# A change to a kernel

A Trainium2 kernel in Tile. Each change is traced through the code before it is run; then its result is given, and at the end why.

## The inputs

From the reference program:

~~~python
D_MODEL = 1024
BATCH = 1
SEQ = 256
DEPTH = 4
GRID_W = 64
CTX_LEN = 256
F32 = jnp.float32
NORM_EPS = 1e-6
NEG_INF = -1e30
A_WIDTH = D_MODEL // 2
A_HEAD_DIM = 64
A_HEADS = A_WIDTH // A_HEAD_DIM
A_DECAY_LORA = 64
A_ICLR_LORA = 64
A_GATE_LORA = 128
A_GN_EPS = 64e-5
A_COLS = 3 * A_WIDTH + A_DECAY_LORA + A_ICLR_LORA + A_GATE_LORA
A_SPLITS = [A_WIDTH, 2 * A_WIDTH, 3 * A_WIDTH, 3 * A_WIDTH + A_DECAY_LORA, 3 * A_WIDTH + A_DECAY_LORA + A_ICLR_LORA]
B_WIDTH = D_MODEL // 2
B_HEAD_DIM = 64
B_HEADS = B_WIDTH // B_HEAD_DIM
NA_ROWS = 8
NA_COLS = 16
NA_QBLOCK = 16
NA_KCOLS = 32
B_COLS = 3 * B_WIDTH
C_WIDTH = D_MODEL // 2
C_HEAD_DIM = 128
C_HEADS = C_WIDTH // C_HEAD_DIM
C_CONV = 5
C_CHUNK = 64
C_COLS = 4 * C_WIDTH + 4 * C_HEADS
D_WIDTH = D_MODEL // 2
D_GROUP = 16
D_GROUPS = D_WIDTH // D_GROUP
D_STATE = 64
EVEN_COLS = A_COLS + B_COLS
ODD_COLS = C_COLS + D_WIDTH
FFN_HIDDEN = -(-8 * D_MODEL // (3 * 256)) * 256
_first_inputs = setup_inputs
~~~

The reference program's inputs, by name, type and shape:

~~~text
x: float32 [1, 256, 1024]
c: float32 [1, 1024]
ctx: float32 [1, 256, 1024]
c_ctx: float32 [1024]
mod_w: float32 [4, 1024, 6144]
mod_b: float32 [4, 6144]
norm_mix: float32 [4, 1024]
norm_ffn: float32 [4, 1024]
w_in_even: float32 [2, 1024, 3328]
w_in_odd: float32 [2, 1024, 2576]
w_out: float32 [4, 1024, 1024]
a_mu: float32 [2, 1792]
a_w0: float32 [2, 2, 512]
a_w2: float32 [2, 2, 64, 512]
a_a0: float32 [2, 2, 512]
a_a2: float32 [2, 2, 64, 512]
a_g2: float32 [2, 128, 512]
a_kk: float32 [2, 512]
a_ka: float32 [2, 512]
a_rk: float32 [2, 8, 64]
a_lnx_g: float32 [2, 512]
a_lnx_b: float32 [2, 512]
b_rpb: float32 [2, 8, 15, 31]
c_conv: float32 [2, 5, 1536]
c_alog: float32 [2, 2, 4]
c_dtb: float32 [2, 2, 4]
c_onorm: float32 [2, 128]
d_are: float32 [2, 2, 32, 64]
d_aim: float32 [2, 2, 32, 64]
d_logdt: float32 [2, 2, 32]
d_bre: float32 [2, 32, 64, 16]
d_bim: float32 [2, 32, 64, 16]
d_cre: float32 [2, 32, 16, 64]
d_cim: float32 [2, 32, 16, 64]
d_d: float32 [2, 512]
d_glu: float32 [2, 512, 512]
f_gate: float32 [4, 1024, 2816]
f_up: float32 [4, 1024, 2816]
f_down: float32 [4, 2816, 1024]
final_norm: float32 [1024]
~~~

## The kernel

This version passes the check below. Parts that the changes do not touch are left out, as marked.

~~~python
import math
from contextlib import ExitStack
from itertools import chain
import numpy as np
import concourse.bass as bass
import concourse.tile as tile
from concourse import mybir
import concourse._compat as _compat
def _quiet(msg, *args, **kwargs):
    pass
_compat.warn_once_per_call_stack = _quiet
_compat.log.warn_once_per_call_stack = _quiet
# ... lines 13 to 18 left out
PSUM = bass.MemoryType.PSUM
D = 1024
T = 256
NT = 512
# ... lines 23 to 36 left out
class Net:
# ... lines 38 to 54 left out
    def load_consts(self, name, pool):
        nc = self.nc
        off, n = CONST_OFF[name]
        t = pool.tile([128, n], F32, name="cst_" + name)
        nc.sync.dma_start(t, self.a["k_" + name])
        for part, (o, w) in off.items():
# ... lines 61 to 63 left out
    def pm(self, shape=(128, 512)):
        return self.psm.tile(list(shape), F32, name="m")
# ... lines 66 to 101 left out
    def mod_units(self, l):
# ... lines 103 to 111 left out
        for u in range(24):
            p = self.pg()
            for k in range(KT):
# ... lines 115 to 118 left out
                nc.tensor.matmul(p[c:c + 32, :256], self.cnd[:, k, :], wt[:, k % 4, :], start=k < 4, stop=k >= 4,
                                 skip_group_check=True)
            row = self.tmp.tile([128, 256], F32, name="mrow")
            nc.scalar.copy(row, p[:, :256])
            for j in range(2):
                nc.tensor.matmul(p[:, 256 + 2 * j:258 + 2 * j], row[:, j * 128:(j + 1) * 128], self.sel,
                                 start=True, stop=True, skip_group_check=True)
# ... lines 126 to 128 left out
    def unit(self, src, kt, cols):
# ... lines 130 to 138 left out
        nc.vector.tensor_tensor(wl[:, :n], w[:, :n], wh[:, :n].bitcast(F32), op=ALU.subtract)
        return view(wh), view(wl)
    def mm3(self, out, pairs, start=True, stop=True):
        nc = self.nc
        n = len(pairs)
        for i, (ah, al, bh, bl) in enumerate(pairs):
# ... lines 145 to 167 left out
    def gemm_tok(self, W, c0, cols, xh, xl, done):
        nc = self.nc
        for u0 in range(c0, c0 + cols, 256):
# ... lines 171 to 173 left out
            for k0 in range(0, KT, ku):
                wh, wl = self.unit(W[:, k0:k0 + ku, u0:u0 + n], ku, n)
                for kk in range(ku):
                    k = k0 + kk
                    for t in range(4):
                        o = ps[t // 2][:, t % 2, :n]
                        tk = slice(t * 128, (t + 1) * 128)
                        nc.tensor.matmul(o, xh[:, k, tk], wh[:, kk, :], start=k == 0 and t % 2 == 0, stop=False,
                                         skip_group_check=True)
                        nc.tensor.matmul(o, xh[:, k, tk], wl[:, kk, :], start=False, stop=False, skip_group_check=True)
                        nc.tensor.matmul(o, xl[:, k, tk], wh[:, kk, :], start=False, stop=k == KT - 1,
                                         skip_group_check=True)
# ... lines 186 to 203 left out
    def split(self, y, oh, ol):
        self.nc.scalar.copy(oh, y)
        self.nc.vector.tensor_tensor(ol, y, oh.bitcast(F32), op=ALU.subtract)
    def rstd_bcast(self, tok, name="rstd"):
# ... lines 208 to 211 left out
        for k in range(KT):
            sq = self.tmp.tile([128, NT], F32, name="sq")[:, :n]
            nc.scalar.activation(sq, self.hT[:, k, tok], AF.Square)
            for t in range(nt):
                nc.tensor.matmul(ss[:, t:t + 1], sq[:, t * 128:(t + 1) * 128], self.ones[:, 0:1],
                                 start=k == 0 and t == 0, stop=k == KT - 1, skip_group_check=True)
# ... lines 218 to 227 left out
    def norm_mod(self, l, g, which, tok):
# ... lines 229 to 237 left out
        for k in range(KT):
            t = self.tmp.tile([128, NT], F32, name="nt")
            for s, half in HALF:
# ... lines 241 to 245 left out
                nc.scalar.activation(nh[:, k, half], t[:, half], AF.Identity, bias=b)
                nc.vector.scalar_tensor_tensor(nl[:, k, half], t[:, half], b, nh[:, k, half].bitcast(F32),
                                               op0=ALU.add, op1=ALU.subtract)
# ... lines 249 to 267 left out
    def ffn(self, l, tok, fp, step):
# ... lines 269 to 275 left out
        for nb in (6, 6, 6, 4):
            gh = fp.tile([128, 6, NT], F32R, name="gh", bufs=2)
            gl = fp.tile([128, 6, NT], F32R, name="gl", bufs=2)
            for u in range(nb // 2):
# ... lines 280 to 284 left out
                def up(m, p):
# ... lines 286 to 289 left out
                    nc.vector.tensor_tensor(gl[:, i, tok], s, gh[:, i, tok].bitcast(F32), op=ALU.subtract)
# ... lines 291 to 294 left out
            self.gemm(Wd[:, b0:b0 + nb, :], nb, 0, D, gh, gl, tok, lambda k, p: self.add_h(l, 40, k, p, tok))
# ... lines 296 to 311 left out
def base_consts():
    c = {}
    c["ident"] = np.eye(128, dtype=np.float32)
    c["ones"] = np.ones((128, 128), np.float32)
    c["mhalf"] = np.full((128, 8), -0.5, np.float32)
# ... lines 317 to 323 left out
CONST_OFF, CONST_ARR = {}, {}
def add_consts(name, parts):
    off, o = {}, 0
    for k, v in parts.items():
        off[k] = (o, v.shape[1])
        o += v.shape[1]
    CONST_OFF[name] = (off, o)
# ... lines 331 to 336 left out
def rwkv_consts():
# ... lines 338 to 344 left out
    hi = np.zeros((128, 2), np.float32)
    hi[:64, 0] = 1
    hi[64:, 1] = 1
    c["hind"] = hi
    m = np.ones((128, 512), np.float32)
# ... lines 350 to 352 left out
class Rwkv:
# ... lines 354 to 391 left out
    def shifted(self, key, cols):
# ... lines 393 to 397 left out
        for c, dst, src in ((0, slice(1, 518), slice(0, 517)), (1, slice(0, 517), slice(1, 518)),
                            (2, slice(66, 261), slice(1, 196)), (2, slice(261, 517), slice(260, 516)),
                            (3, slice(1, 196), slice(66, 261)), (3, slice(261, 517), slice(262, 518))):
            nc.sync.dma_start(sh[c::4, :n, dst], pd[:n, c::4, src].rearrange("n p t -> p n t"))
        for i, c in enumerate(cols):
            d = self.n.tmp.tile([128, NT], F32, name="nt")
            for x, y, z in ((p[:, i, :256].rearrange("p (r w) -> p r w", w=64), rows(sh[:, i, :]),
                             d[:, :256].rearrange("p (r w) -> p r w", w=64)),
                            (p[:, i, 256:], sh[:, i, 261:517], d[:, 256:])):
                nc.vector.tensor_tensor(z, y, x, op=ALU.subtract)
# ... lines 408 to 419 left out
    def tok_sums(self, prod, out):
        for t in range(4):
            self.nc.tensor.matmul(out[:, 2 * t:2 * t + 2], prod[:, t * 128:(t + 1) * 128], self.n.hind,
                                  start=True, stop=True, skip_group_check=True)
# ... lines 424 to 429 left out
    def transp(self, src, dst):
        ps = self.n.pm()
        for t in range(4):
            self.nc.tensor.transpose(ps[:, t * 128:(t + 1) * 128], src[:, t * 128:(t + 1) * 128], self.n.ident)
        self.nc.scalar.copy(dst, ps.rearrange("p (t c) -> p t c", t=4))
# ... lines 435 to 449 left out
        ps = n.pm()
# ... lines 451 to 463 left out
    def front(self, hp, d, S):
# ... lines 465 to 474 left out
        nc.scalar.activation(lw, pw, AF.Tanh, bias=self.w0h[:, i:i + 1], scale=0.5)
# ... lines 476 to 480 left out
        nc.scalar.activation(eG, G, AF.Exp)
        en = G
        nc.scalar.activation(en, G, AF.Exp, scale=-1.0)
# ... lines 484 to 486 left out
        nc.scalar.activation(ta, pa, AF.Tanh, bias=self.a0h[:, i:i + 1], scale=0.5)
# ... lines 488 to 494 left out
        lo, hi, ed = (slice(0, 63), slice(1, 64), 0) if d == 0 else (slice(1, 64), slice(0, 63), 63)
        kkc, eGc = ch(kk), ch(eG)
        nc.vector.scalar_tensor_tensor(oa[:, :, hi], kkc[:, :, hi], -1.0, eGc[:, :, lo], op0=ALU.mult, op1=ALU.mult)
# ... lines 498 to 512 left out
        for h in range(2):
            hs = slice(64 * h, 64 * h + 64)
            for tp in range(2):
                pg = n.pm((128, 2, 4, 64))
                for tq in range(2):
                    for b in range(2):
                        for c2 in range(2):
                            o = (2 * tp + tq) * 128 + c2 * 64
                            tk = slice(o, o + 64)
                            nc.tensor.matmul(pg[64 * c2:64 * c2 + 64, tq, 2 * b:2 * b + 2, :], bk[hs, b, tk],
                                             X["ar"][hs, :, tk], start=True, stop=True, skip_group_check=True)
                for j, (o, w) in enumerate(((X["gm"][:, 2 * tp:2 * tp + 2, h, 0:2], 0), (ak[:, 2 * tp:2 * tp + 2, h], 2),
# ... lines 525 to 539 left out
        ps = n.pm((128, 4, 128))
        for t in range(4):
            for h in range(2):
                for c2 in range(2):
                    cs = slice(64 * c2, 64 * c2 + 64)
                    nc.tensor.matmul(ps[cs, t, 64 * h:64 * h + 64], ak[cs, t, h, :], V[cs, t, 64 * h:64 * h + 64],
                                     start=True, stop=True, skip_group_check=True)
# ... lines 547 to 555 left out
    def back(self, hp, d, S):
# ... lines 557 to 560 left out
        if 1:
# ... lines 562 to 567 left out
            for tp in range(2):
                ps = n.pm((128, 2, 2, 128))
                for t in (2 * tp, 2 * tp + 1):
                    for h in range(2):
                        hs = slice(64 * h, 64 * h + 64)
                        for c2 in range(2):
                            cs = slice(64 * c2, 64 * c2 + 64)
                            nc.tensor.matmul(ps[cs, t % 2, :, hs], Y[cs, 2 * t + h, :], AV[cs, t, :, hs],
                                             start=True, stop=True, skip_group_check=True)
# ... lines 577 to 581 left out
            for t in range(4):
                for c2, h, cs, hs in quads:
                    nc.tensor.matmul(ps2[c2][hs, t, :], WU[cs, t, 0, hs], BK[cs, 0, t, hs], start=True, stop=True,
                                     skip_group_check=True)
# ... lines 586 to 589 left out
            for t in range(4):
                for c2, h, cs, hs in quads:
                    nc.tensor.matmul(ps2[c2][hs, t, :], BK[cs, 0, t, hs], WU[cs, t, 1, hs], start=True, stop=False,
                                     skip_group_check=True)
                    nc.tensor.matmul(ps2[c2][hs, t, :], BK[cs, 1, t, hs], V[cs, t, hs], start=False, stop=True,
                                     skip_group_check=True)
# ... lines 596 to 601 left out
            for t in range(4):
                for c2, h, cs, hs in quads:
                    nc.tensor.matmul(ps2[c2][hs, t, :], WU[cs, t, 0, hs], gm[cs, t, h, 1, :],
                                     start=True, stop=True, skip_group_check=True)
# ... lines 606 to 608 left out
            for t in range(4):
                for h in range(2):
                    hs = slice(64 * h, 64 * h + 64)
                    for i in range(2):
                        for c2 in range(2):
                            cs = slice(64 * c2, 64 * c2 + 64)
                            nc.tensor.matmul(pO[cs, t, hs], gm[cs, t, h, 1 + i, :], WU[cs, t, 1, hs] if i == 0 else V[cs, t, hs],
                                             start=d == 0 and t == 0 and h == 0 and i == 0, stop=False, skip_group_check=True)
            order = [4, 5, 6, 7, 0, 1, 2, 3] if d == 0 else [7, 6, 5, 4, 3, 2, 1, 0]
            st = B[:, order[0] // 2, order[0] % 2, :]
            for j, c in enumerate(order):
# ... lines 620 to 628 left out
                nc.tensor.matmul(pO[cs, t, :], RW[:, t, c2, :], wide, start=False, stop=d == 1, skip_group_check=True)
# ... lines 630 to 632 left out
                for h in range(2):
                    hs = slice(64 * h, 64 * h + 64)
                    nc.tensor.matmul(ps[hs], Phi[hs, t, c2, :], st[hs], start=True, stop=True, skip_group_check=True)
                st = pl.tile([128, 64], F32, name="st", bufs=4)
                nc.vector.scalar_tensor_tensor(st, ps, X["D"][:, c:c + 1], B[:, t, c2, :], op0=ALU.mult, op1=ALU.add)
    def readout(self, hp, S, yt):
# ... lines 639 to 646 left out
        nc.vector.tensor_tensor(c, o, b8(mean), op=ALU.subtract)
# ... lines 648 to 660 left out
        nc.scalar.activation(y, pt, AF.Identity, scale=self.lg[:, hp:hp + 1], bias=self.lb[:, hp:hp + 1])
# ... lines 662 to 692 left out
def merge_blocks(n, Y, N, nm, w):
# ... lines 694 to 699 left out
    ps = n.pm((128, 8, 64))
    for m in range(nm):
        for a, c in blk:
            h = slice(a.start, a.start + 16)
            nc.tensor.matmul(ps[a, m, :16], N[m][h, c:c + 32], X[h, m, :16], start=True, stop=True,
                             tile_position=(a.start, a.start), skip_group_check=True)
    nc.scalar.activation(R[:, :, :16], ps[:, :nm, :16], AF.Copy, scale=n.odd16)
    for m in range(nm):
        for a, c in blk:
            nc.tensor.matmul(ps[a.start:a.start + 16, m, 32:48], R[a, m, :16], Y[a, m, c + 16:c + 32], start=True, stop=True,
                             tile_position=(a.start, a.start), skip_group_check=True)
    for k, (a, c) in enumerate(blk):
# ... lines 712 to 715 left out
    ps = n.pm((128, 8, 64))
    for m in range(nm):
        for (a, c), (b, e) in ((blk[0], blk[1]), (blk[2], blk[3])):
            nc.tensor.matmul(ps[b, m, :32], N[m][a, e:e + 32], X[a, m, :], start=True, stop=True,
                             tile_position=(a.start, b.start), skip_group_check=True)
    for b, e in blk[1::2]:
        nc.scalar.copy(R[b], ps[b, :nm, :32])
    for m in range(nm):
        for (a, c), (b, e) in ((blk[0], blk[1]), (blk[2], blk[3])):
            nc.tensor.matmul(ps[a, m, 32:64], R[b, m, :], Y[b, m, e:e + 32], start=True, stop=True,
                             tile_position=(b.start, a.start), skip_group_check=True)
# ... lines 727 to 736 left out
class Na:
# ... lines 738 to 741 left out
        self.qk = [net.dram.tile([2, 128, NT], F32, name=f"qkd{hp}") for hp in range(4)]
        self.vd = net.dram.tile([4, 128, 512], F32, name="vd")
    def project_qk(self, hp, i, nh, nl):
        nc, n = self.nc, self.n
        def done(m, ps):
            ev = n.gp.tile([128, NT], F32, name="ev", bufs=2)
            nc.scalar.activation(ev, ps, AF.Copy, scale=(0.125, 1.0)[i])
            nc.sync.dma_start(self.qk[hp][i], ev)
        n.gemm(self.W, KT, self.c0 + 512 * i + 128 * hp, 128, nh, nl, slice(0, NT), done)
    def project_v(self, half, nh, nl):
        nc, n = self.nc, self.n
        def done(t, c, w, ps):
            ev = n.gp.tile([128, 256], F32, name="evv", bufs=2)
            nc.scalar.copy(ev, ps)
            nc.sync.dma_start(self.vd[t, :, 256 * half:256 * half + 256], ev)
        n.gemm_tok(self.W, self.c0 + 1024 + 256 * half, 256, nh, nl, done)
    def start(self, pool):
        self.p = pool
        self.n.load_consts("na", pool)
        self.V = pool.tile([128, 4, 512], F32, name="naV")
        self.nc.sync.dma_start(self.V, self.vd.rearrange("t p c -> p t c"))
    def bias(self, h):
        nc, n = self.nc, self.n
        B = self.p.tile([128, 2, 4, 64], F32, name="naB", bufs=2)
        r = self.a["b_rpb"]
        for qr in range(4):
            o = r.offset + (self.e * 8 + h) * 465 + (7 - qr) * 31 - 48
            src = bass.AP(tensor=r.tensor, offset=o, ap=[[1, 64], [31, 4], [1, 64]])
            nc.sync.dma_start(B[64 * (qr % 2):64 * (qr % 2) + 64, qr // 2], src)
        nc.gpsimd.tensor_tensor(B.rearrange("p q r k -> p (q r) k"), B.rearrange("p q r k -> p (q r) k"),
                                n.nmask[:, None, :].to_broadcast([128, 8, 64]), op=ALU.add)
        return B
    def heads(self, hp, yt):
        nc, n = self.nc, self.n
        qk = self.p.tile([128, 2, NT], F32, name="naqk", bufs=2)
        nc.sync.dma_start(qk, self.qk[hp].rearrange("i p t -> p i t"))
        y = yt.tile()
        for h in range(2):
            hs = slice(64 * h, 64 * h + 64)
            B = self.bias(2 * hp + h)
            PT = self.p.tile([128, 4, 256], F32, name="naPT", bufs=2)
            PTc = self.p.tile([128, 2, 256], F32, name="naPTc", bufs=2)
            for qt in range(4):
                lat = qt < 2
                k0 = 0 if lat else 256
                ps = n.pg()
                nc.tensor.matmul(ps[:, k0:], qk[hs, 0, qt * 128:(qt + 1) * 128], qk[hs, 1, k0:], start=True,
                                 stop=not lat)
                if lat:
                    nc.tensor.matmul(ps[:, :256], n.ident, B[:, qt, :, ::-1], start=False, stop=True)
                P = self.p.tile([128, 512], F32, name="naP", bufs=4)
                mx = n.tmp.tile([128, 1], F32, name="mx", bufs=4)
                nc.vector.tensor_reduce(mx, ps[:, k0:], axis=AX.X, op=ALU.max, negate=True)
                sm = n.tmp.tile([128, 1], F32, name="sm", bufs=4)
                nc.scalar.activation(P[:, k0:], ps[:, k0:], AF.Exp, bias=mx, accum_out=sm)
                nc.vector.reciprocal(sm, sm)
                nc.vector.tensor_scalar(P[:, k0:], P[:, k0:], sm, None, op0=ALU.mult)
                pt = n.pg((128, 4, 128))
                for b in range(k0 // 128, 4):
                    nc.tensor.transpose(pt[:, b, :], P[:, b * 128:(b + 1) * 128], n.ident)
                q = slice((qt % 2) * 128, (qt % 2) * 128 + 128)
                if lat:
                    nc.scalar.copy(PT[:, :, q], pt)
                else:
                    nc.scalar.copy(PTc[:, :, q], pt[:, 2:, :])
            vs = slice((2 * hp + h) * 64, (2 * hp + h) * 64 + 64)
            po = n.pg()
            for b in range(4):
                nc.tensor.matmul(po[hs, :256], self.V[:, b, vs], PT[:, b, :], start=b == 0, stop=b == 3,
                                 skip_group_check=True)
            for b in range(2):
                nc.tensor.matmul(po[hs, 256:], self.V[:, 2 + b, vs], PTc[:, b, :], start=False, stop=b == 1,
                                 skip_group_check=True)
            nc.scalar.copy(y[hs], po[hs])
        yt.put(4 + hp, y)
NEG = -1e30
def gdn_consts():
    c = {}
    p = np.arange(128)
    s, t = p[:, None], p[None, :]
# ... lines 822 to 827 stand in the diff
    c["neg1a"] = g(s >= t)
    return c
add_consts("gdn", gdn_consts())
class Gdn:
    def __init__(self, net, o, pool, with_ctx):
        self.n, self.nc, self.p, self.o, self.a = net, net.nc, pool, o, net.a
        self.nq = 4 if with_ctx else 2
        nc, a = self.nc, net.a
        self.W = a["w_in_odd"][o].rearrange("(j p) n -> p j n", p=128)
        cw = pool.tile([60, 128], F32, name="cw")
        nc.sync.dma_start(cw, a["c_conv"][o].rearrange("k (j p) -> (k j) p", p=128))
        ps = net.pm()
        nc.tensor.transpose(ps[:, :60], cw, net.ident[:60, :60])
        self.cw = pool.tile([128, 5, 12], F32, name="cwT")
        nc.scalar.copy(self.cw.rearrange("p k j -> p (k j)"), ps[:, :60])
        self.ybs = [pool.tile([128, 4, 128], F32, name=f"gYb{i}") for i in range(2)]
        for b in self.ybs:
            nc.gpsimd.memset(b, 0.0)
        self.on = net.vecs(pool, "onorm", x=a["c_onorm"][o])["x"]
        self.al = pool.tile([128, 8], F32, name="al")
        self.db = pool.tile([128, 8], F32, name="db")
        for t, name in ((self.al, "c_alog"), (self.db, "c_dtb")):
            s = a[name]
            nc.sync.dma_start(t, bass.AP(tensor=s.tensor, offset=s.offset + o * 8, ap=[[0, 128], [1, 8]]))
        shape = ([128, self.nq * 128], [128, NT], [128, NT], [128, self.nq * 128])
        self.qkvz = [[net.dram.tile(w, F32, name=f"{c}d{h}_{w[1]}") for c, w in zip("qkvz", shape)] for h in range(4)]
    def gates(self, nh, nl):
        nc, n, pl = self.nc, self.n, self.p
        t8 = lambda name: pl.tile([128, 4, 8], F32, name=name)
        g = pl.tile([128, 4, 16], F32, name="gates")
        n.gemm_tok(self.W, 2048, 16, nh, nl, lambda t, c, w, ps: nc.vector.tensor_copy(g[:, t, :], ps))
        x, y, gv = t8("gx"), t8("gy"), t8("gv")
        bc = lambda v: v[:, None, :].to_broadcast([128, 4, 8])
        nc.vector.tensor_tensor(x, g[:, :, 8:16], bc(self.db), op=ALU.add)
        nc.scalar.activation(y, x, AF.Abs)
        nc.scalar.activation(y, y, AF.Exp, scale=-1.0)
        nc.scalar.activation(y, y, AF.Ln, bias=1.0)
        nc.vector.scalar_tensor_tensor(y, x, 0.0, y, op0=ALU.max, op1=ALU.add)
        ea = pl.tile([128, 8], F32, name="ea")
        nc.scalar.activation(ea, self.al, AF.Exp)
        nc.vector.scalar_tensor_tensor(gv, y, -1.0, bc(ea), op0=ALU.mult, op1=ALU.mult)
        self.beta, self.nbeta = t8("beta"), t8("nbeta")
# ... lines 870 to 887 stand in the diff
        col = 4 * i + h
        def done(m, ps):
            y = n.gp.tile([128, NT], F32, name="cy", bufs=2)[:, :nt]
            th = n.gp.tile([128, NT], F32, name="cth", bufs=2)[:, :nt]
            if i < 3:
                x = n.gp.tile([128, NT], F32, name="ev", bufs=2)[:, :nt]
                nc.scalar.copy(x, ps)
                nc.vector.tensor_scalar(y, x, self.cw[:, 2, col:col + 1], None, op0=ALU.mult)
                v = lambda z: z.rearrange("p (s t) -> p s t", t=256)
                for k in (0, 1, 3, 4):
                    o = k - 2
                    di = slice(max(0, -o), 256 - max(0, o))
                    si = slice(max(0, o), 256 + min(0, o))
                    nc.vector.scalar_tensor_tensor(v(y)[:, :, di], v(x)[:, :, si], self.cw[:, k, col:col + 1],
                                                   v(y)[:, :, di], op0=ALU.mult, op1=ALU.add)
                x = y
            else:
                x = ps
            nc.scalar.activation(th, x, AF.Tanh, scale=0.5)
            nc.vector.scalar_tensor_tensor(y, th, 1.0, x, op0=ALU.add, op1=ALU.mult)
            nc.sync.dma_start(self.qkvz[h][i], y)
        n.gemm(self.W, KT, 512 * i + 128 * h, 128, nh, nl, slice(0, nt), done)
    def pre(self, h):
        nc, n, pl, nq = self.nc, self.n, self.p, self.nq
        S = {"d": []}
        x = pl.tile([128, 3, NT], F32, name="gqkv", bufs=2)
        for i in (1, 0, 2):
            nt = self.qkvz[h][i].shape[1]
            nc.sync.dma_start(x[:, i, :nt], self.qkvz[h][i])
        q, k, v = x[:, 0], x[:, 1], x[:, 2]
        ps = n.pm()
        for i, (y, nt) in enumerate(((q, nq), (k, 4))):
            sq = n.tmp.tile([128, NT], F32, name="sq")
            nc.scalar.activation(sq[:, :nt * 128], y[:, :nt * 128], AF.Square)
            for t in range(nt):
                nc.tensor.matmul(ps[:, 4 * i + t:4 * i + t + 1], sq[:, t * 128:(t + 1) * 128], n.ones[:, 0:1],
                                 start=True, stop=True, skip_group_check=True)
        r8 = pl.tile([128, 2, 4], F32, name="gr8", bufs=2)
        psv = ps[:, :8].rearrange("p (i t) -> p i t", i=2)
        if nq < 4:
            nc.vector.memset(r8, 1.0)
        for i, nt in ((0, nq), (1, 4)):
            nc.vector.tensor_scalar(r8[:, i, :nt], psv[:, i, :nt], 0.25, 1e-12, op0=ALU.mult, op1=ALU.add)
        rf = r8.rearrange("p i t -> p (i t)")
        nc.gpsimd.tensor_tensor(rf, rf, n.mhalf, op=ALU.pow)
        nc.vector.tensor_scalar(r8[:, 0], r8[:, 0], 0.5 * 128 ** -0.5, None, op0=ALU.mult)
        nc.vector.tensor_scalar(r8[:, 1], r8[:, 1], 0.5, None, op0=ALU.mult)
        S["kq"] = kq = pl.tile([128, 2, NT], F32, name="kq", bufs=2)
        for j, y, i, nt in ((0, k, 1, 4), (1, q, 0, nq)):
            pb = n.pm()
            for t in range(nt):
                nc.tensor.transpose(pb[:, t * 128:(t + 1) * 128], r8[:, i, t:t + 1].to_broadcast([128, 128]), n.ident)
            nc.vector.tensor_tensor(kq[:, j, :nt * 128], y[:, :nt * 128], pb[:, :nt * 128], op=ALU.mult)
        S["K"] = pl.tile([128, 4, 128], F32, name="gK", bufs=2)
        S["V"] = pl.tile([128, 4, 128], F32, name="gV", bufs=2)
        for src, dst, sc in ((kq[:, 0, :], S["K"], 1.0), (v, S["V"], 0.5)):
            ps = n.pm()
            for t in range(4):
                nc.tensor.transpose(ps[:, t * 128:(t + 1) * 128], src[:, t * 128:(t + 1) * 128], n.ident)
            nc.scalar.activation(dst, ps.rearrange("p (t c) -> p t c", t=4), AF.Copy, scale=sc)
        S["gm"] = gm = pl.tile([128, 2, 4, 128], F32, name="ggm", bufs=2)
        for tp in range(2):
            w = 2 if 2 * tp < nq else 1
            ps = n.pm((128, 2, 2, 128))
            for t in range(2):
                tk = slice((2 * tp + t) * 128, (2 * tp + t) * 128 + 128)
                nc.tensor.matmul(ps[:, t, :w, :], kq[:, 0, tk], kq[:, :w, tk], start=True, stop=True, skip_group_check=True)
            for j in range(w):
                nc.scalar.copy(gm[:, j, 2 * tp:2 * tp + 2, :], ps[:, :, j, :])
        return S
    def front(self, h, d, S):
        nc, n, pl, nq = self.nc, self.n, self.p, self.nq
        kq, K, V, gm = S["kq"], S["K"], S["V"], S["gm"]
        X = {}
        S["d"].append(X)
        i = 4 * d + h
        col = lambda z: z[:, :, i:i + 1].to_broadcast([128, 4, 128])
        neg = lambda m: m[:, None, :].to_broadcast([128, 4, 128])
        tile = lambda name, b=1: pl.tile([128, 4, 128], F32, name=name, bufs=b)
        pr = n.pm((128, 4, 128))
        for t in range(4):
            nc.tensor.transpose(pr[:, t, :], self.gc[:, t, i:i + 1].to_broadcast([128, 128]), n.ident)
        F, E = tile("gF"), tile("gE")
# ... lines 971 to 977 stand in the diff
            nc.vector.tensor_tensor(F, F, neg(n.neg0), op=ALU.add)
            nc.scalar.activation(E, F, AF.Exp)
            nc.gpsimd.tensor_tensor(X["A"][:, :nq], E[:, :nq], gm[:, 1, :nq], op=ALU.mult)
        else:
            nc.vector.scalar_tensor_tensor(E, F, -1.0, neg(n.neg1n), op0=ALU.mult, op1=ALU.add)
            nc.scalar.activation(E, E, AF.Exp)
            nc.vector.tensor_tensor(F, F, neg(n.neg1a), op=ALU.add)
            nc.scalar.activation(F, F, AF.Exp)
            nc.gpsimd.tensor_tensor(X["A"][:, :nq], F[:, :nq], gm[:, 1, :nq], op=ALU.mult)
        nc.vector.tensor_tensor(E, E, col(self.nbeta), op=ALU.mult)
        nc.vector.tensor_tensor(X["N"], E, gm[:, 0], op=ALU.mult)
        scr = n.dram.tile([128, 4, 128], F32, name="gscr")
        nc.sync.dma_start(scr, X["N"])
        X["Y"] = self.ybs[d]
        inverse_blocks(n, pl, scr, 4, 128, X["Y"])
        X["Kt"] = tile("gKt", 2)
        nc.gpsimd.tensor_tensor(X["Kt"], K, col(self.el), op=ALU.mult)
        X["VK"] = pl.tile([128, 4, 2, 128], F32, name="gVK", bufs=2)
        nc.gpsimd.tensor_tensor(X["VK"][:, :, 1, :], K, col(self.eg if d == 0 else self.beg), op=ALU.mult)
        if d == 0:
            nc.scalar.copy(X["VK"][:, :, 0, :], V)
        else:
            nc.gpsimd.tensor_tensor(X["VK"][:, :, 0, :], V, col(self.beta), op=ALU.mult)
    def back(self, h, d, S):
        nc, n, pl, nq = self.nc, self.n, self.p, self.nq
        if d == 0:
            S["pO"] = n.pso.tile([128, 4, 128], F32, name="o")
        pO = S["pO"]
        mm = lambda o, a, b, st=True, sp=True: nc.tensor.matmul(o, a, b, start=st, stop=sp, skip_group_check=True)
        X = S["d"][d]
        i = 4 * d + h
        N = [X["N"][:, t, :] for t in range(4)]
        Y = X["Y"]
        merge_blocks(n, Y, N, 4, 128)
        merge_halves(n, pl, Y, N)
        A, Kt, VK, qe = X["A"], X["Kt"], X["VK"], X["qe"]
        UW = pl.tile([128, 4, 2, 128], F32, name="gUW")
        for tp in range(2):
            ps = n.pm((128, 2, 2, 128))
            for t in (2 * tp, 2 * tp + 1):
                if d == 0:
                    mm(ps[:, t % 2], Y[:, t, :], VK[:, t])
                    nc.scalar.activation(UW[:, t], ps[:, t % 2], AF.Copy, scale=self.beta[:, t, i:i + 1])
                else:
                    mm(ps[:, t % 2, 0], Y[:, t, :], Kt[:, t, :])
                    if t < nq:
                        mm(ps[:, t % 2, 1], Y[:, t, :], A[:, t, :])
            if d == 1:
                w = 2 if 2 * tp < nq else 1
                nc.scalar.copy(UW[:, 2 * tp:2 * tp + 2, :w], ps[:, :, :w])
        if d == 0:
            u, w, z, at = (lambda t: UW[:, t, 0, :]), (lambda t: UW[:, t, 1, :]), (lambda t: Kt[:, t, :]), (lambda t: A[:, t, :])
        else:
            u, w, z, at = (lambda t: VK[:, t, 0, :]), (lambda t: VK[:, t, 1, :]), (lambda t: UW[:, t, 0, :]), (lambda t: UW[:, t, 1, :])
        order = [2, 3, 0, 1] if d == 0 else [3, 2, 1, 0]
        Phi = pl.tile([128, 2, 128], F32, name="gPhi")
        ps = n.pm((128, 4, 128))
        for j, t in enumerate(order[1:3]):
            mm(ps[:, j, :], w(t), z(t))
        nc.scalar.activation(Phi, ps[:, :2], AF.Copy, scale=-1.0)
        pB = n.pm((128, 4, 128))
        mm(pB[:, 0, :], z(order[0]), u(order[0]))
        RW = pl.tile([128, 4, 128], F32, name="gRW")
        ps = n.pm((128, 4, 128))
        for t in range(nq):
            mm(ps[:, t, :], w(t), at(t))
        nc.vector.tensor_tensor(RW[:, :nq], qe[:, :nq], ps[:, :nq], op=ALU.subtract)
        st = pl.tile([128, 128], F32, name="gst", bufs=4)
        nc.vector.tensor_copy(st, pB[:, 0, :])
        for t in range(nq):
            mm(pO[:, t, :], at(t), u(t), d == 0 and t == 0, False)
        for j, t in enumerate(order):
            if j == 0:
                continue
            if j < 3:
                mm(pB[:, j, :], z(t), u(t), True, False)
                mm(pB[:, j, :], Phi[:, j - 1, :], st, False, True)
            if t < nq:
                mm(pO[:, t, :], RW[:, t, :], st, False, d == 1)
            if j < 3:
                so = st
                st = pl.tile([128, 128], F32, name="gst", bufs=4)
                nc.vector.scalar_tensor_tensor(st, so, self.gl[:, t, i:i + 1], pB[:, j, :], op0=ALU.mult, op1=ALU.add)
    def readout(self, h, S, yt):
        nc, n, nq, pl = self.nc, self.n, self.nq, self.p
        pO = S["pO"]
        nt = nq * 128
        o = pl.tile([128, 4, 128], F32, name="go")
        nc.scalar.copy(o[:, :nq], pO[:, :nq])
        sq = n.tmp.tile([128, NT], F32, name="sq")
        ss = pl.tile([128, 4], F32, name="gss")
        for t in range(nq):
            nc.scalar.activation(sq[:, t * 128:(t + 1) * 128], o[:, t, :], AF.Square, accum_out=ss[:, t:t + 1])
        nc.vector.tensor_scalar(ss[:, :nq], ss[:, :nq], 1.0 / 128, EPS, op0=ALU.mult, op1=ALU.add)
        rs = pl.tile([128, 4], F32, name="grs")
        nc.gpsimd.tensor_tensor(rs[:, :nq], ss[:, :nq], n.mhalf[:, :nq], op=ALU.pow)
        nc.vector.tensor_tensor(o[:, :nq], o[:, :nq], rs[:, :nq, None].to_broadcast([128, nq, 128]), op=ALU.mult)
        pt = n.pm()
        for t in range(nq):
# ... lines 1077 to 1083 left out
def merge_halves(n, pl, Y, N):
    nc = n.nc
    lo, hi = slice(0, 64), slice(64, 128)
    X = pl.tile([128, 4, 64], F32, name="gX")
    px = n.pm((128, 8, 64))
    for t in range(4):
        nc.tensor.transpose(px[lo, t, :], Y[lo, t, lo], n.ident[lo, lo])
    nc.scalar.copy(X[lo], px[lo, :4])
    for t in range(4):
        nc.tensor.matmul(px[hi, t, :], N[t][lo, hi], X[lo, t, :], start=True, stop=True, skip_group_check=True)
    nc.scalar.copy(X[hi], px[hi, :4])
    for t in range(4):
        nc.tensor.matmul(px[lo, 4 + t, :], X[hi, t, :], Y[hi, t, hi], start=True, stop=True, skip_group_check=True)
    nc.vector.tensor_copy(Y[lo, :, hi], px[lo, 4:])
# ... lines 1098 to 1105 left out
class S5Weights:
# ... lines 1107 to 1126 left out
    def exp(self, out, x, lo=-170.0, hi=88.0):
# ... lines 1128 to 1132 left out
        v.tensor_scalar(r, x, lo, hi, op0=ALU.max, op1=ALU.min)
# ... lines 1134 to 1143 left out
        v.tensor_tensor(k, k, m, op=ALU.subtract)
# ... lines 1145 to 1149 left out
    def params(self):
# ... lines 1151 to 1156 left out
        row = self.q.tile([128, 2, 16, 2], F32, name="s5row")
        s = a["d_logdt"]
        nc.sync.dma_start(row, bass.AP(tensor=s.tensor, offset=s.offset + o * 64, ap=[[0, 128], [1, 64]]))
# ... lines 1160 to 1169 left out
        for i, c in enumerate(_parts()):
# ... lines 1171 to 1188 left out
        for e in range(2, 9):
            h = e // 2
            g = e - h
            pr, pi, qr, qi = ap[:, 0, h, :], ap[:, 1, h, :], ap[:, 0, g, :], ap[:, 1, g, :]
            v.tensor_tensor(t1, pr, qr, op=ALU.mult)
            v.tensor_tensor(t2, pi, qi, op=ALU.mult)
            v.tensor_tensor(ap[:, 0, e, :], t1, t2, op=ALU.subtract)
            v.tensor_tensor(t1, pr, qi, op=ALU.mult)
# ... lines 1197 to 1205 left out
        for dst, p, q, op in ((cr, ar, ai, ALU.add), (ci, ai, ar, None)):
# ... lines 1207 to 1210 left out
            else:
                v.tensor_tensor(t1, abi, ar, op=ALU.mult)
                v.tensor_tensor(t2, am, ai, op=ALU.mult)
                v.tensor_tensor(t1, t1, t2, op=ALU.subtract)
            v.tensor_tensor(dst, t1, den, op=ALU.mult)
        b = self.q.tile([128, 2, 16, 16], F32, name="s5b")
        self.c = pl.tile([128, 2, 16, 16], F32, name="s5cc")
        for i, (bn, cn) in enumerate((("d_bre", "d_cre"), ("d_bim", "d_cim"))):
# ... lines 1219 to 1230 left out
        for d in range(2):
# ... lines 1232 to 1234 left out
            v.tensor_tensor(self.bb[:, 0, d], self.bb[:, 0, d], tb, op=ALU.subtract)
# ... lines 1236 to 1245 left out
    def cmul(self, out, p, q, pw, neg, shape):
# ... lines 1247 to 1251 left out
        v.tensor_tensor(out[0], out[0], t1, op=ALU.subtract)
        v.tensor_tensor(out[1], p, wi, op=ALU.mult)
        v.tensor_tensor(t1, q, wr, op=ALU.mult)
        if neg:
            v.scalar_tensor_tensor(out[1].rearrange("p q e j -> p q (e j)"), out[1].rearrange("p q e j -> p q (e j)"), -1.0,
                                   t1.rearrange("p q e j -> p q (e j)"), op0=ALU.mult, op1=ALU.subtract)
        else:
            v.tensor_tensor(out[1], out[1], t1, op=ALU.add)
    def powers(self, d, qt, lo, hi, rev):
        out = []
        for i in range(2):
            z = self.ap[:, i, lo:hi + 1, 16 * d + 4 * qt:16 * d + 4 * qt + 4]
            if rev:
                z = z[:, ::-1, :]
            z = z.rearrange("p e q -> p q e")[:, :, :, None].to_broadcast([128, 4, hi + 1 - lo, 16])
# ... lines 1267 to 1286 left out
    def toeplitz(self, qt, X):
        nc, n = self.nc, self.n
        pz = n.pm((128, 2, 256))
        for q in range(4):
            for g in range(2):
# ... lines 1292 to 1295 left out
                for d in range(2):
                    for i in range(2):
                        e = slice(0, 8) if d == 0 else slice(1, 9)
                        c0 = 112 if d == 0 else 0
                        nc.tensor.matmul(o[:, c0:c0 + 128], self.bb[gs, i, d, 4 * qt + q, :],
                                         X[d][gs, i, q, e, :].rearrange("p e j -> p (e j)"),
                                         start=first, stop=d == 1 and i == 1, skip_group_check=True,
# ... lines 1303 to 1315 left out
class S5:
# ... lines 1317 to 1342 left out
    def inject(self, qt, d):
# ... lines 1344 to 1347 left out
        for i in range(2):
            for q in range(4):
                for g in range(2):
# ... lines 1351 to 1353 left out
                    nc.tensor.matmul(pv[64 * g:64 * g + 64, q, i, :], w[:, i, q, 64 * g:64 * g + 64], U,
                                     start=True, stop=True, skip_group_check=True)
# ... lines 1356 to 1367 left out
    def outputs(self, qt):
# ... lines 1369 to 1397 left out
        for q in range(4):
            for g in range(2):
# ... lines 1400 to 1402 left out
                nc.tensor.matmul(o, T[:, gg // 4, gg % 4, :], self.U[:, 8 * qt + gg, k0:], start=first[g], stop=False,
                                 skip_group_check=True)
                first[g] = False
                for d in range(2):
                    e = slice(1, 9) if d == 0 else slice(0, 8)
                    for i in range(2):
                        nc.tensor.matmul(o, X[d][gs, i, q, e, :].rearrange("p e j -> p (e j)"), SN[gs, d, i, q, :],
                                         start=False, stop=d == 1 and i == 1, skip_group_check=True)
# ... lines 1411 to 1454 left out
def even_layer(n, l, nh, nl, pump):
    e = l // 2
    yt = Mixed(n, NT)
    with n.tc.tile_pool(name="even", bufs=1) as pl:
# ... lines 1459 to 1484 left out
        for i, (hp, d) in enumerate(units):
# ... lines 1486 to 1513 left out
def odd_layer(n, l, nh, nl, pump, weights):
# ... lines 1515 to 1517 left out
    with ExitStack() as st:
# ... lines 1519 to 1560 left out
        for i, (h, d) in enumerate(units):
# ... lines 1562 to 1590 left out
def trunk(tc, a, out):
    with ExitStack() as ctx:
        n = Net(tc, a, ctx)
        full, lat = slice(0, NT), slice(0, 256)
        n.open_g(2)
        fp = tc.tile_pool(name="f0", bufs=1)
# ... lines 1597 to 1607 left out
        for l in range(DEPTH):
            tok = full if l < DEPTH - 1 else lat
# ... lines 1610 to 1613 left out
            nh, nl = n.norm_mod(l, gm[l], 0, full)
# ... lines 1615 to 1619 left out
            fp = tc.tile_pool(name=f"f{l + 1}", bufs=1)
# ... lines 1621 to 1659 left out
~~~

## The check

Each version is built for the chip and then run in the instruction-level simulator with its race detector on. The run must end, and the outputs must be finite and agree with the reference within bounds. A version can fail by a data race, a semaphore race, a deadlock, NaN or inf, wrong values, a read of memory that it has not written, or a refusal by the build. The simulator fills memory that was never written with NaN and refuses most reads of bytes that still belong to an earlier tile. Tile gives a tile its slot at its first write; tiles of one tag take their slots in the order in which the code first writes them, while other ready work may be reordered; a deadlock over slots is found when the kernel is built.

## Change 1, to the kernel above

~~~diff
--- before.py
+++ after.py
@@ -822,6 +822,8 @@
     f = lambda m: m.astype(np.float32)
     c["tri0"] = f(s <= t)
     c["tri1"] = f(s >= t)
+    c["ctr0"] = f((s <= t) & (s >= 64)) - f((s > t) & (s < 64))
+    c["ctr1"] = f((s >= t) & (s < 64)) - f((s < t) & (s >= 64))
     g = lambda ok: np.where(ok, 0.0, NEG).astype(np.float32)
     c["neg0"] = g(s <= t)
     c["neg1n"] = g(s < t)
@@ -870,18 +872,24 @@
         nc.scalar.activation(self.beta, g[:, :, 0:8], AF.Tanh, scale=0.5)
         nc.vector.tensor_scalar(self.beta, self.beta, 0.5, 0.5, op0=ALU.mult, op1=ALU.add)
         nc.vector.tensor_scalar(self.nbeta, self.beta, -1.0, None, op0=ALU.mult)
-        self.gc, self.eg, self.beg, self.el, self.gl = t8("gc"), t8("eg"), t8("beg"), t8("el"), t8("gl")
-        ps = n.pm((128, 3, 4, 8))
+        self.gc, self.off, self.eg, self.beg, self.el, self.gl = (
+            t8(name) for name in ("gc", "goff", "eg", "beg", "el", "gl"))
+        gsum = t8("gsum")
+        ps = n.pm((128, 7, 4, 8))
         gf = gv.rearrange("p t x -> p (t x)")
-        for i, m in enumerate((n.tri0, n.tri1, n.ones)):
-            nc.tensor.matmul(ps[:, i].rearrange("p t x -> p (t x)"), m, gf, start=True, stop=True, skip_group_check=True)
-        for d in range(2):
-            nc.vector.tensor_copy(self.gc[:, :, 4 * d:4 * d + 4], ps[:, d, :, 4 * d:4 * d + 4])
-        nc.vector.tensor_tensor(self.el, ps[:, 2], self.gc, op=ALU.subtract)
+        full, lo, hi = slice(0, 128), slice(0, 64), slice(64, 128)
+        for i, (m, r) in enumerate(((n.ctr0, full), (n.ctr1, full), (n.tri0, full), (n.tri1, full), (n.ones, lo),
+                                    (n.ones, hi), (n.ones, full))):
+            nc.tensor.matmul(ps[:, i].rearrange("p t x -> p (t x)"), m[r], gf[r], start=True, stop=True,
+                             skip_group_check=True)
+        for i, dst in enumerate((self.gc, gsum, self.off)):
+            for d in range(2):
+                nc.vector.tensor_copy(dst[:, :, 4 * d:4 * d + 4], ps[:, 2 * i + d, :, 4 * d:4 * d + 4])
+        nc.vector.tensor_tensor(self.el, ps[:, 6], gsum, op=ALU.subtract)
         nc.scalar.activation(self.el, self.el, AF.Exp)
-        nc.scalar.activation(self.eg, self.gc, AF.Exp)
+        nc.scalar.activation(self.eg, gsum, AF.Exp)
         nc.vector.tensor_tensor(self.beg, self.eg, self.beta, op=ALU.mult)
-        nc.scalar.activation(self.gl, ps[:, 2], AF.Exp)
+        nc.scalar.activation(self.gl, ps[:, 6], AF.Exp)
     def project(self, h, i, nh, nl):
         nc, n = self.nc, self.n
         nt = (self.nq if i in (0, 3) else 4) * 128
@@ -971,7 +979,8 @@
         nc.vector.tensor_tensor(F, pr, col(self.gc), op=ALU.subtract)
         X["qe"] = qe = tile("gqe", 2)
         qf = qe.rearrange("p t s -> p (t s)")[:, :nq * 128]
-        nc.scalar.activation(qf, pr[:, :nq].rearrange("p t s -> p (t s)"), AF.Exp)
+        for t in range(nq):
+            nc.scalar.activation(qe[:, t, :], pr[:, t, :], AF.Exp, bias=self.off[:, t, i:i + 1])
         nc.gpsimd.tensor_tensor(qf, qf, kq[:, 1, :nq * 128], op=ALU.mult)
         X["A"], X["N"] = tile("gA", 2), tile("gN", 2)
         if d == 0:
~~~

### Trace

**Step 1. The diff, hunk by hunk.**
- `gdn_consts` gains `ctr0` and `ctr1`, each [128,128] fp32. The const tile grows by 1 KiB per partition.
- `gates` adds `self.off` (tag `goff`) and `gsum`. The PSUM tile of tag `m` grows from (128,3,4,8) to (128,7,4,8). Seven matmuls replace three, and two of them take 64-row slices of both operands. `self.gc` now holds a centred sum, and `gsum` the plain one. `el`, `eg` and `gl` read `ps[:, 6]` or `gsum`.
- `front`: one Exp over `pr[:, :nq]` becomes nq Exps of [128,128], each with `bias=self.off[:, t, i:i + 1]`.

**Step 2. Are the centred constants right?** The matmul computes lhsT.T @ rhs, so out[t] = sum over s of m[s,t]·g[s].
- `ctr0`, t=100: s in 64..100 count +1, and s > 100 with s < 64 is empty. This gives G_100 − G_63.
- `ctr0`, t=10: the first term is empty, and s in 11..63 count −1. This gives G_10 − G_63. At t=63 the result is 0.
- `ctr1`, with R_t the sum over s ≥ t. At t=10, s in 10..63 count +1, giving R_10 − R_64. At t=100, s in 64..99 count −1, giving R_100 − R_64. At t=64 the result is 0.

Both agree with the plain sum minus a midpoint constant. Each mask is cast to float before the subtraction, so no boolean subtraction occurs.

**Step 3. Are offsets and indices paired correctly?** The matmul slots are 0 ctr0, 1 ctr1, 2 tri0, 3 tri1, 4 ones lo, 5 ones hi, 6 ones full. The copies use `2 * i + d`: `gc` takes 0 and 1, `gsum` takes 2 and 3, `off` takes 4 and 5. For d=0 the offset must be G_63, the sum over s in 0..63, which is slot 4. For d=1 it must be R_64, the sum over 64..127, which is slot 5. Columns 4d..4d+3 match `i = 4 * d + h`. The ones matrix spreads each offset over all 128 output partitions. The values are right.

**Step 4. The consumers.** `F = pr - gc` takes a difference of two centred sums, so the offset cancels. `qe` = exp(centred + off) restores the plain exponential, and the bias is a [128,1] fp32 SBUF operand, legal for ScalarE. `el` = exp(total − gsum), `eg` = exp(gsum), and `gl` = exp(total) from slot 6. `beg` follows from `eg`. Nothing printed still reads `self.gc` as a plain sum. For nq=2 the loop writes `qe[:, 0:2]`, exactly what `qf` covers.

**Step 5. Names, writers and space.** `self.off` is fully written by two copies covering columns 0..3 and 4..7 for all four t, and so is `gsum`. `gf` comes from `gv`, written whole before. The lines of `load_consts` that bind names are left out; the printed loop goes over all parts, `ctr0` and `ctr1` among them. The PSUM tile needs 7·4·8·4 = 896 bytes, inside one 2 KiB bank. SBUF grows by 1 KiB of constants and two small tiles; the total cannot be formed here.

**Step 6. Does a later `start=True` damage an earlier slot?** Each of the seven matmuls has `start=True, stop=True` and its own 32 columns. The Trainium skill's page "PSUM — Partial Sum Buffer" states that the first matmul of a group clears bits and not data. Nothing accumulates, so the values survive.

**Step 7. Where do the two half matmuls sit in the array?** At i=4, `m[r], gf[r]` are `ones[0:64]` and `gf[0:64]`: K=64, SBUF start partition 0, row tile 0. At i=5 they start at partition 64: K=64, row tile 64. Both write 128 output partitions, so each covers all four quadrants. Their columns are 128..159 and 160..191 of the same `ps`, which is one bank. The matmuls are adjacent on the TensorE queue.

Does anything order their writes? The columns are disjoint, no engine reads between them, and both are TensorE instructions, so no semaphore lies between them. The Trainium skill's page "TensorE: Matmul & The Clock Gate" describes matmuls on distinct row groups running concurrently, starting about 4 ns apart. In-order completion does not separate overlapping streams. The PSUM page says two TensorE writes from different row tiles of one tiling mode into one bank × quadrant raise `PSUM_COLLISION`, and that software must synchronise them. Each write streams N=32 fp32 columns, far above the four columns named there. Tile gives two TensorE instructions only queue order here, which does not cover different row tiles.

**Step 8. Could the full-height neighbours shield them?** Slots 3 and 6 have K=128 and occupy every row group, but they stand before i=4 and after i=5. Nothing stands between 4 and 5. The suspicion therefore remains.

**Step 9. Does the surrounding code show the same pair unordered?** In `Rwkv.front`, `pg` is taken inside the loop over `h`, so the rows `hs` of one bank are always the same row tile. In `Rwkv.back`, `ps2[c2]` selects a separate tile per row half `cs`. The `pO[cs, ...]` writes take rows `cs` and land on partitions `cs`, so their quadrants differ. In `merge_halves`, `px[lo, 4 + t]` comes from rows `hi` after transposes from rows `lo` into the same quadrants. The copy into `X[lo]`, the next matmuls and the copy into `X[hi]` form a waited chain between them. In `toeplitz` the lines that place `o` are left out. None of the fully printed places has the pair of step 7.

**Step 10. Remaining places.** The extra ScalarE Exps read `pr` while VectorE also reads it for `F`. Tile tracks same-bank pairs of two engines within a tensor and serialises them. VectorE copies from `ps` and the ScalarE Exp from `ps[:, 6]` are covered by the same tracking, and they wait on the matmuls.

**Step 11. Weighing.** The arithmetic, indices, shapes and operands hold. The one fault is the pair i=4 and i=5: row tiles 0 and 64 writing one PSUM bank across the same quadrants, with nothing between them. It occurs in every call of `gates`, on the fixed order of the TensorE queue. The forecast is a PSUM bank conflict reported by the race detector; the remaining doubt is whether the check models row tiles this closely.

Verdict before the run: it fails with a data race (chance of passing: 17 in 100).

### Result

The version failed with a data race.

~~~text
PsumBankConflict: PSUM bank conflict (core 0): PE WRITE(m_10840) and the earlier PE WRITE(m_10840) both use PSUM bank 6, partitions 0-31, and nothing orders them: the earlier instruction is PE instruction #6088 and engine PE is only synchronized with PE instructions through #6075. PSUM collision: two Tensor Engine matmuls from different row tiles (stationary operands at SBUF partitions 0 and 64, tiling mode 64x128) write the same PSUM bank quadrant (partitions 0-127 and 0-127) without ordering. The PE array runs different row tiles of one tiling mode concurrently; on trn2 this is NRT error 1004 (PSUM_COLLISION) at 4 or more fp32 columns per matmul and silently wrong sums at 1-2 columns.
Prior Instruction I-10845 :  PE Matmult out=[dt.float32@m_10840_set+128:[[224, 128], [1, 32]]] in=[dt.float32@gv_10819_set:[[32, 64], [1, 32]], dt.float32@cst_base_75_set+128:[[267, 64], [1, 128]]] start_tensor_calc=True stop_tensor_calc=True tile_size=(64, 128) tile_position=(0, 0) 
Current Instruction I-10846 :  PE Matmult out=[dt.float32@m_10840_set+160:[[224, 128], [1, 32]]] in=[dt.float32@gv_10819_set+2048:[[32, 64], [1, 32]], dt.float32@cst_base_75_set+17216:[[267, 64], [1, 128]]] start_tensor_calc=True stop_tensor_calc=True tile_size=(64, 128) tile_position=(64, 0) 
~~~

## Trying a fix

Step 7 found this fault. I-10845 and I-10846 are slots 4 and 5, columns +128 and +160 of `m_10840`, bank 6, with tile_position (0, 0) and (64, 0). `m[r], gf[r]` with `lo` and `hi` set it off; a repair needs both offsets from full-height operands.

~~~diff
--- before.py
+++ after.py
@@ -878,8 +878,8 @@
         ps = n.pm((128, 7, 4, 8))
         gf = gv.rearrange("p t x -> p (t x)")
-        full, lo, hi = slice(0, 128), slice(0, 64), slice(64, 128)
-        for i, (m, r) in enumerate(((n.ctr0, full), (n.ctr1, full), (n.tri0, full), (n.tri1, full), (n.ones, lo),
-                                    (n.ones, hi), (n.ones, full))):
-            nc.tensor.matmul(ps[:, i].rearrange("p t x -> p (t x)"), m[r], gf[r], start=True, stop=True,
+        mid0 = n.tri0[:, 63:64].to_broadcast([128, 128])
+        mid1 = n.tri1[:, 64:65].to_broadcast([128, 128])
+        for i, m in enumerate((n.ctr0, n.ctr1, n.tri0, n.tri1, mid0, mid1, n.ones)):
+            nc.tensor.matmul(ps[:, i].rearrange("p t x -> p (t x)"), m, gf, start=True, stop=True,
                              skip_group_check=True)
         for i, dst in enumerate((self.gc, gsum, self.off)):
~~~

Column 63 of `tri0` is one for rows 0..63, and column 64 of `tri1` for rows 64..127, so slots 4 and 5 keep their sums. All seven matmuls now contract over 128 rows, so no two row tiles meet. Tile shapes and SBUF stay as they were. The new risk is a broadcast stationary operand in a plain matmul; the kernel's transposes already take one. A second, hidden fault remains possible but unlikely. Chance of passing: 90 in 100.

The patched version passed the check.

The run confirms that full-height operands remove the conflict and that the build takes a broadcast stationary operand; the patched version was not run on a chip. The patch cures the fault. It gives up the half-height operands, and nothing of the centred sums. "a repair needs both offsets from full-height operands" is too strong: a separate PSUM tile for one offset would also part the writes. No fully printed place shows the same slip.

## Why change 1 failed

The deciding rule is in the message and in the Trainium skill's page "PSUM — Partial Sum Buffer": different row tiles of one tiling mode may not write one bank × quadrant together, and software must separate them. Before the change, `n.tri0`, `n.tri1` and `n.ones` were each used over all 128 rows, so queue order was enough. A chip would be harmed, by the message's error 1004; that is not run on a chip here.

The trace in hindsight. The forecast was right, and step 7 decided it. Step 8 correctly found that slots 3 and 6 do not separate the pair. Step 9 left `toeplitz` open because lines there are left out, and its remark on `ps2[c2]` rests on an allocation that is also left out. Its statement that the `pO[cs, ...]` writes take rows `cs` is false for the products from `RW[:, t, c2, :]`, which contract over all 128 rows; they are not another row tile of the same tiling mode, so the step's conclusion stands. Step 5 left the space total and the name binding in `load_consts` open; the build reached the simulator, and the patched version keeps `ctr0`, `ctr1`, `goff` and `gsum`. That pass also supports the arithmetic of steps 2 to 4. The doubt in step 11, whether the check models row tiles, is settled by the message.

To carry over. When a change slices the contraction rows of matmuls that share a PSUM tile, check each pair of one tiling mode whose operands start in different row tiles: if their outputs meet in one bank × quadrant, queue order and disjoint columns do not protect them.
